# A change to a kernel

A Trainium2 kernel in raw Bass. Each change is traced through the code before it is run; then its result is given, and at the end why.

## The inputs

From the reference program:

~~~python
D_MODEL = 1024
BATCH = 1
SEQ = 512
DEPTH = 1
POOL_WIDTH = D_MODEL // 2
POOL_WINDOWS = (2, 4, 8, 16)
N_POOL_GROUPS = len(POOL_WINDOWS)
POOL_GROUP = POOL_WIDTH // N_POOL_GROUPS
HEAD_DIM = 64
N_HEADS = (D_MODEL // 2) // HEAD_DIM
N_KV = 2
HEADS_PER_KV = N_HEADS // N_KV
Q_WIDTH = N_HEADS * HEAD_DIM
KV_WIDTH = N_KV * HEAD_DIM
CMP_STRIDE = 16
CMP_BLOCK = 2 * CMP_STRIDE
CMP_HIDDEN = 4 * HEAD_DIM
SLC_BLOCK = 64
N_SELECT = 16
WINDOW = 512
Q_BLOCK = SLC_BLOCK
ALIBI_MAX = 8.0
MIX_SIZES = (POOL_WIDTH, Q_WIDTH, KV_WIDTH, KV_WIDTH, KV_WIDTH, KV_WIDTH, KV_WIDTH, KV_WIDTH, 3 * N_HEADS, 2 * D_MODEL)
MIX_IN = sum(MIX_SIZES)
V_SLOTS = (3, 5, 7)
D_FF = 2816
ALPHA = (2.0 * DEPTH) ** 0.25
BETA = (8.0 * DEPTH) ** -0.25
LN_EPS = 1e-5
NEG = -1e30
FORCE = 1e9
kernel_name = 'hybrid_pool_nsa_macaron_block'
~~~

The reference program's inputs, by name, type and shape:

~~~text
x: float32 [1, 512, 1024]
c: float32 [1, 1024]
ln_in_g: float32 [1024]
ln_in_b: float32 [1024]
w_ada: float32 [1, 1024, 9216]
b_ada: float32 [1, 9216]
ffn1_w_in: float32 [1, 1024, 5632]
ffn1_w_out: float32 [1, 2816, 1024]
ln1_g: float32 [1, 1024]
ln1_b: float32 [1, 1024]
w_mix_in: float32 [1, 1024, 3864]
pool_w: float32 [1, 4, 128, 128]
pool_scale: float32 [1, 512]
cmp_pos_k: float32 [1, 32, 64]
cmp_k_w1: float32 [1, 2048, 256]
cmp_k_w2: float32 [1, 256, 64]
cmp_pos_v: float32 [1, 32, 64]
cmp_v_w1: float32 [1, 2048, 256]
cmp_v_w2: float32 [1, 256, 64]
w_branch_a: float32 [1, 512, 1024]
w_branch_b: float32 [1, 512, 1024]
w_mix_out: float32 [1, 1024, 1024]
ln2_g: float32 [1, 1024]
ln2_b: float32 [1, 1024]
ffn2_w_in: float32 [1, 1024, 5632]
ffn2_w_out: float32 [1, 2816, 1024]
ln3_g: float32 [1, 1024]
ln3_b: float32 [1, 1024]
~~~

## The kernel

This version passes the check below. Parts that the changes do not touch are left out, as marked.

~~~python
import math
from contextlib import ExitStack
import numpy as np
import concourse.bass as bass
from concourse import mybir
F32 = mybir.dt.float32
F32R = mybir.dt.float32r
ALU = mybir.AluOpType
ACT = mybir.ActivationFunctionType
AX = mybir.AxisListType
P = 128
D = 1024
T = 512
KT = D // P
TT = T // P
F = 2816
FT = F // P
HEADS, HEAD = 8, 64
GROUPS = 2
HPG = HEADS // GROUPS
STRIDE = 16
N_CMP = T // STRIDE - 1
CROWS = 32 + N_CMP
CPAD = 32
HID_T = 2
PAIRS = 16
WINDOWS = (2, 4, 8, 16)
NEG = -1e30
EPS = 1e-5
ALPHA = 2.0 ** 0.25
GELU_A, GELU_B = math.sqrt(2.0 / math.pi), 0.044715
OUT_SPLIT = (8, 7, 7)
IN_PANELS = 2 * FT
OUT_PANELS = 3 * KT
MIX = ["kc", "vc", "u0", "u1", "u2", "u3", "gate", "q0", "q1", "q2", "q3", "kslc", "kwin",
       "vslc", "vwin", "poolw"]
MIX8 = [n for n in MIX if n != "poolw"]
B_FFN1 = 0
B_MIX = B_FFN1 + IN_PANELS + OUT_PANELS
B_BRANCH = B_MIX + len(MIX)
B_MIXOUT = B_BRANCH + 3 * KT
B_FFN2 = B_MIXOUT + KT
N_PANELS = B_FFN2 + IN_PANELS + OUT_PANELS
assert B_MIX % 4 == 0 and B_FFN2 % 4 == 0
C_BADA, C_LNG, C_LNB, C_PSCALE, C_C = 0, 72, 104, 136, 140
N_COLS = 148
LNS = 4
P_OFF = [0, 128, 384, 768]
P_LEN = 1280
PAIR_UNITS = [(j, br) for j in range(HPG) for br in range(2)]
NPU = len(PAIR_UNITS)
TURNS = [(0, (0, 1)), (1, (0, 1)), (2, (0,)), (2, (1,)), (3, (0,)), (3, (1,))]
TURN_BANK = [4, 5, 7]
PT_T = 3 * P
PT_LEN = 13 * P
O_BANK = 6
FIRST = 6
FIRST_LOADS = [("p", 0), ("a", 0), ("a", 1), ("a", 2), ("a", 3), ("p", 1), ("a", 4), ("a", 5), ("p", 2), ("a", 6),
               ("a", 7), ("p", 3), ("p", 4), ("p", 5), ("p", 6)]
FIRST_SPLITS = [[2], [3], [4], [5], [], [6], [], []]
AHEAD = 4
FIRST_BANK = [6, 7, 4, 5, 6, 7, 6, 7]
POOL_NORM = 5
LAST_ORDER = [0, 1, 5, 2, 3, 6, 4, 7]
SBUF_BASE = 16512
O_X = SBUF_BASE
O_HHI = O_X + 4 * KT * T
O_HLO = O_HHI + 4 * KT * T
O_RAW = O_HLO + 4 * KT * T
O_WHI = O_RAW + 2 * 4096
O_WLO = O_WHI + 4 * 4096
O_ADARAW = O_WLO + 4 * 4096
O_ACC = O_ADARAW + 3 * 2048
O_SCR = O_ACC + 3 * 4096
O_REGION = O_SCR + 4 * 2048
O_CONST = O_REGION + 2 * FT * 4 * T
def need(eng, sem, value):
    if not isinstance(value, int) or value > 0:
        eng.wait_ge(sem, value)
def build(nc, xT, cols, ada_w, ada1, ffn_in, ffn_out, mix_w, pool_w, branch_w, mixout_w,
          w1, w2, pos, ident_in, dist_in, cbias_in, cmask_in, icnt_in, out):
    with ExitStack() as ctx:
        def at(name, shape, offset, dt=F32):
            return nc.alloc_sbuf_tensor_at(name, shape, dt, offset=offset)
        ctx.enter_context(nc.sbuf_tensor("whole", [P, 53200], F32))
        X = at("X", [P, KT, T], O_X)
# ... lines 87 to 92 left out
        acc = at("acc", [P, 3, 1024], O_ACC)
        scr = at("scr", [P, 4, T], O_SCR)
        hbuf = at("hbuf", [P, KT, T], O_REGION + 20480)
        act_hi = at("act_hi", [P, FT, T], O_REGION, F32R)
        act_lo = at("act_lo", [P, FT, T], O_REGION + FT * 2048, F32R)
        ada_first = [at(f"ada_first{k}", [P, KT, 2 * P], O_REGION + (8192 * k if k < 2 else 20480 + 8192 * k))
                     for k in range(KT)]
        R = O_REGION
        cpad = at("cpad", [P, KT, 32], R + 86016)
        arow = at("arow", [P, KT, 2 * P], O_ACC)
        sqsum = at("sqsum", [P, T], R + 16384)
        pick = at("pick", [P, 2], R + 89088)
        first_b = at("first_b", [P, 8], R + 89600)
        qT = at("qT", [P, 4, T], R)
        kT = at("kT", [P, 2, T], R + 8192)
        V = at("V", [P, 2, TT, P], R + 12288)
        vT = at("vT", [P, 2, T], R + 16384)
        w1v = at("w1v", [P, PAIRS, 256], R)
        blocks = at("blocks", [P, 4, PAIRS // 2, 64], R + 20480)
        PT = at("PT", [P, 2, 2, PT_LEN], O_ADARAW)
        Pr = at("Pr", [P, 2, 2, P_LEN], R + 20480)
        pads = at("pads", [P, 4, 528], R + 30720)
        hidden = at("hidden", [P, 4, 64], R + 39168)
        cbias = at("cbias", [P, TT, HEADS, N_CMP], R + 40960)
        PcT = at("PcT", [P, GROUPS, T], R + 40960)
        dist = at("dist", [P, T], R + 45056)
        abias = [at("abias0", [P, 2, T], R + 47104), at("abias1", [P, 2, T], R + 16384)]
        Pc = at("Pc", [P, TT, HEADS, CPAD], R + 51200)
        cmask = at("cmask", [P, TT, CPAD], R + 55296)
        G = at("G", [P, TT, 24], R + 55808)
        nmax = at("nmax", [P, 64], R + 56192)
        psumv = at("psumv", [P, 64], R + 56448)
        pscl = at("pscl", [P, 64], R + 56704)
        cst = at("cst", [P, 3, 32], R + 56960)
        pool_hi = at("pool_hi", [P, 4, T], R + 57344, F32R)
        pool_lo = at("pool_lo", [P, 4, T], R + 65536, F32R)
        o_hi = at("o_hi", [P, 4, T], R + 73728, F32R)
        o_lo = at("o_lo", [P, 4, T], R + 81920, F32R)
        w1k = at("w1k", [P, PAIRS, 256], R + 73728)
        mixed_hi = at("mixed_hi", [P, KT, T], R, F32R)
        mixed_lo = at("mixed_lo", [P, KT, T], R + 16384, F32R)
        tab = at("tab", [P, 2, 2, T], R + 32768)
        o = O_CONST
        ident = at("ident", [P, P], o)
        ones = at("ones", [P, P], o + 512)
        VC = at("VC", [P, P], o + 1024)
# ... lines 139 to 141 left out
        cact = at("cact", [P, 8], o + 2624)
        posv = at("posv", [P, 2, PAIRS], o + 2688)
        w2s = at("w2s", [P, 2, HID_T, HEAD], o + 2816)
        icnt = at("icnt", [P, 4, 16], o + 3840)
# ... lines 146 to 149 left out
        psum = ctx.enter_context(nc.psum_tensor("psum", [P, 8, T], F32))
        def bank(n, w=T):
            return psum[:, n, 0:w]
        def sem(name):
            return ctx.enter_context(nc.semaphore(name))
# ... lines 155 to 222 left out
        cmp_act = sem("cmp_act")
# ... lines 224 to 254 left out
        ADA_BASE = {1: 0, "mix": 48, 2: 96}
        N_ADA = {1: 6, "mix": 6, 2: 2}
        ADA_CHUNK = {1: 2, "mix": 5, 2: 8}
        ADA_SLOT = {1: [0, 0, 0], "mix": [16, 16, 16], 2: [32, 32, 32]}
        def ada_slot_count(phase, step, q):
            per = 2 if N_ADA[phase] == 6 else 1
            return ADA_SLOT[phase][q % 3] + per * step + q // 3 + 1
        def in_base(n):
            return B_FFN1 if n == 1 else B_FFN2
        def chunk_base(n):
            return 0 if n == 1 else FT
        @block.sync
        def _(sp):
            def panel(p, src, width=1024, slot=None):
                need(sp, split_done, p - 1)
                sp.dma_start(raw[:, slot, 0:width], src).then_inc(raw_landed[slot], 16)
            def ada_unit(phase, step, q):
                u = ADA_BASE[phase] + N_ADA[phase] * step + q
                need(sp, ada_used, u - (2 if N_ADA[phase] == 6 else 1))
                col = (ADA_CHUNK[phase] + q // 2) * 1024 + (q % 2) * 512
                sp.dma_start(ada_raw[:, q % 3, :], ada_w[step, :, col:col + 512]).then_inc(
                    ada_landed[q % 3], 16)
            def feed_forward(n):
                base = in_base(n)
                def step(it, with_ada, with_panels=True):
                    for j in range(4):
                        c = 2 * it + 2 + j // 2
                        if with_panels:
                            panel(base + 4 * it + 4 + j, ffn_in[n - 1, c, j % 2, :, :], slot=j % 2)
                        if with_ada:
                            per = N_ADA[n]
                            for q in ([0, 1], [2], [3, 4], [5])[j]:
                                if q < per:
                                    ada_unit(n, it, q)
# ... lines 289 to 322 left out
            def branch_panel(i):
                m, j = divmod(i, 3)
                if m < KT:
                    src = branch_w[m, :, :] if j == 2 else mix_w[k8 + 2 * m + j, :, :]
                    panel(B_BRANCH + i, src, slot=(B_BRANCH + i) % 2)
# ... lines 328 to 344 left out
        def _(gp):
            gp.memset(ones[:, :], 1.0).then_inc(memset_done, 1)
            gp.memset(cpad[:, :, :], 0.0).then_inc(memset_done, 1)
            def split(p, slot):
                gp.wait_ge(split_hi, p + 1)
                gp.tensor_tensor(w_lo[:, slot, :], raw[:, slot % 2, :], w_hi[:, slot, :].bitcast(F32),
                                 ALU.subtract).then_inc(split_done, 1)
# ... lines 352 to 364 left out
            def alibi(j):
                if j >= 2:
                    gp.wait_ge(shifted, 16 * (j - 1))
                if j == 1:
                    gp.wait_ge(v_turned, 2)
                for hd in range(2):
                    gp.tensor_scalar(abias[j % 2][:, hd, :], dist[:, :], 2.0 ** -(HPG * hd + j + 1), None,
                                     ALU.mult).then_inc(bias_made, 1)
            def normalize(u):
                gp.wait_ge(scales_made, 2 * u + 1)
                for t in range(TT - 1):
                    for hd in range(2):
                        n = 8 * u + 2 * t + hd
                        pr = Pr[:, u % 2, hd, P_OFF[t]:P_OFF[t] + P * (t + 1)]
                        gp.tensor_scalar(pr, pr, pscl[:, n:n + 1], None, ALU.mult).then_inc(probs_pool, 1)
# ... lines 380 to 404 left out
            for m in range(POOL_NORM, KT):
                gp.wait_ge(rows_copied, 2 * 1 + 1)
                gp.tensor_tensor(X[:, m, :], X[:, m, :], scr[:, 2, :], ALU.mult).then_inc(pool_scaled, 1)
                gp.wait_ge(rows_copied, 2 * 1 + 2)
                gp.wait_ge(pool_scaled, m - POOL_NORM + 1)
                gp.tensor_tensor(X[:, m, :], X[:, m, :], scr[:, 3, :], ALU.subtract).then_inc(xhat_pool, 1)
        @block.tensor
        def _(pe):
            def product(o_, wslot, kk, xh, xl, first, last):
                ws = slice(kk * P, (kk + 1) * P)
                pe.matmul(o_, w_hi[:, wslot, ws], xh, start=first, stop=False)
                pe.matmul(o_, w_hi[:, wslot, ws], xl, start=False, stop=False)
                return pe.matmul(o_, w_lo[:, wslot, ws], xh, start=False, stop=last)
            def panel_over_h(p, wslot, b, h_wait=None):
                pe.wait_ge(split_done, p + 1)
                for k in range(KT):
                    if h_wait is not None:
                        pe.wait_ge(h_split, h_wait + k + 1)
                    ins = product(bank(b), wslot, k, h_hi[:, k, :], h_lo[:, k, :], k == 0, k == KT - 1)
                ins.then_inc(panels_used, 1)
            def turn_modulation(s, b, taken):
                need(pe, ada_taken, taken)
                for m in range(8):
                    ins = pe.transpose(psum[:, b + m // 4, (m % 4) * P:(m % 4) * P + P],
                                       acc[:, s, m * P:(m + 1) * P], ident[:, :])
                ins.then_inc(ada_cols, 1)
            def first_modulation_rows(k):
                b = FIRST_BANK[k]
                pe.wait_ge(ada0_landed[k], 16)
                if k == 0:
                    pe.wait_ge(cpad_made, 1)
                if k >= AHEAD:
                    pe.wait_ge(first_mod, k - AHEAD + 1 if k < 6 else k - 1)
                for r in range(KT):
                    q = r % 4
                    ins = pe.matmul(psum[32 * q:32 * q + 32, b, 0:2 * P], cpad[:, r, :],
                                    ada_first[k][:, r, :], start=(r < 4), stop=(r >= 4))
                ins.then_inc(first_rows, 1)
            def first_modulation_cols(k):
                b = FIRST_BANK[k]
                pe.wait_ge(first_rows_taken, k + 1)
                for i in range(2):
                    ins = pe.matmul(psum[:, b, 2 * P + 2 * i:2 * P + 2 * i + 2], arow[:, k, P * i:P * i + P],
                                    ones[:, 0:2], start=True, stop=True)
                ins.then_inc(first_cols, 1)
            def first_norm():
                for m in range(KT):
                    if m % 2 == 0:
                        pe.wait_ge(x_landed[m // 2], 16)
                    q = 32 * (m % 2)
                    pe.matmul(psum[q:q + 32, 0, :], ones[:, 0:32], X[:, m, :], start=(m < 2), stop=(m >= 6))
                    pe.wait_ge(x_squared if m % 2 else sq_done, m // 2 + 1)
                    ins = pe.matmul(psum[64 + q:96 + q, 0, :], ones[:, 0:32], hbuf[:, m, :],
                                    start=(m < 2), stop=(m >= 6))
                ins.then_inc(x_summed, 1)
            def first_norm_columns():
                pe.wait_ge(pick_made, 5)
                pe.wait_ge(x_sums_taken, 1)
                for t in range(TT):
                    ins = pe.matmul(psum[:, 1, 2 * t:2 * t + 2], sqsum[:, t * P:(t + 1) * P], pick[:, :],
                                    start=True, stop=True)
                ins.then_inc(x_stats, 1)
            def first_norm_row(i):
                pe.wait_ge(stats_small, i + 1)
                for t in range(TT):
                    ins = pe.matmul(psum[:, 2 + i, t * P:(t + 1) * P], st[:, (0, 5)[i], t:t + 1].broadcast_to([P, P]),
                                    ident[:, :], start=True, stop=True)
                ins.then_inc(rows_ready, 1)
            def norm_stats(L):
                for i, added in enumerate((s_added, q_added)):
                    pe.wait_ge(added, 7 * L)
                    for t in range(TT):
                        ins = pe.transpose(psum[:, 6 + i, t * P:(t + 1) * P],
                                           scr[:, i, t * P:(t + 1) * P], ident[:, :])
                    ins.then_inc(stats_ready, 1)
                for i in range(2):
                    pe.wait_ge(rows_made, 2 * L - 1 + i)
                    pe.matmul(bank(6 + i), ones[:, :], scr[:, i, :], start=True, stop=True).then_inc(rows_ready, 1)
            def feed_forward(n):
                base, cb = in_base(n), chunk_base(n)
                def chunk(it, c2, b, taken=None):
                    c = 2 * it + c2
                    need(pe, hidden_made, cb + c - 1 if taken is None else taken)
                    for gu in range(2):
                        panel_over_h(base + 2 * c + gu, 2 * c2 + gu, b + gu)
# ... lines 490 to 550 left out
                first_modulation_rows(k)
                first_modulation_cols(k)
            feed_forward(1)
            pidx = {name: B_MIX + i for i, name in enumerate(MIX)}
            def k8_panel(name, h_wait=None):
                n = MIX8.index(name)
                b = n % 2
                if n in (2, 3):
                    pe.wait_ge(kv_blocks, 4 * (n - 1))
                if n > 3:
                    pe.wait_ge(act_evac, n - 3)
                p = pidx[name]
                panel_over_h(p, p % 4, b, h_wait)
            k8_panel("kc", 8)
            for name in ("vc", "u0", "u1", "u2", "u3"):
                k8_panel(name)
            pe.wait_ge(mixc_landed, 16 * 5)
            pe.wait_ge(kv_blocks, 8)
            for kv in range(2):
                for i in range(PAIRS):
                    half = i // 8
                    ins = pe.matmul(psum[0:CROWS, 2, 256 * kv:256 * kv + 256],
                                    blocks[:, 2 * kv + half, i % 8, half:half + CROWS], (w1k, w1v)[kv][:, i, :],
                                    start=(i == 0), stop=(i == PAIRS - 1))
            ins.then_inc(cmp_hidden, 1)
            k8_panel("gate")
            pe.wait_ge(cmp_act, 1)
            for n in range(4):
                ins = pe.transpose(psum[:, 3, 64 * n:64 * n + CROWS], scr[0:CROWS, 0, P * n:P * n + P],
                                   ident[0:CROWS, 0:CROWS])
            ins.then_inc(cmp_turned, 1)
            k8_panel("q0")
            pe.wait_ge(cmp_hidden_T, 1)
            for g in range(GROUPS):
                for kt in range(HID_T):
                    pe.matmul(psum[64 * g:64 * g + 64, 2, 0:N_CMP], w2s[:, 0, kt, :],
                              hidden[:, kt, 32 * g:32 * g + N_CMP], start=(kt == 0), stop=(kt == 1))
            for g in range(GROUPS):
                for kt in range(HID_T):
                    ins = pe.matmul(psum[0:31, 2, 64 + 64 * g:128 + 64 * g],
                                    hidden[:, 2 + kt, 32 * g:32 * g + N_CMP], w2s[:, 1, kt, :],
                                    start=(kt == 0), stop=(kt == 1))
            ins.then_inc(cmp_kv, 1)
            pe.wait_ge(act_evac, MIX8.index("gate") - 1)
            for t in range(TT):
                ins = pe.transpose(psum[:, 4, P * t:P * t + P], vT[:, 0, t * P:(t + 1) * P], ident[:, :])
            ins.then_inc(gates_T, 1)
            for name in ("q1", "q2", "q3"):
                k8_panel(name)
            pe.wait_ge(cmp_kv_taken, 2)
            pe.wait_ge(act_evac, MIX8.index("q3") - 1)
            for t in range(TT):
                for j in range(HPG):
                    col = ((t % 2) * HPG + j) * 2 * N_CMP
                    ins = pe.matmul(psum[:, 6 + t // 2, col:col + 2 * N_CMP], qT[:, j, t * P:(t + 1) * P],
                                    kcB[:, :], start=True, stop=True)
                if t % 2:
                    ins.then_inc(cmp_scored, 1)
            k8_panel("kslc")
# ... lines 610 to 763 left out
        def _(act):
            chain = [0]
            def link(ins):
                chain[0] += 1
                ins.then_inc(act_chain, 1)
                act.wait_ge(act_chain, chain[0])
            def split(p, slot, filled):
                act.wait_ge(raw_landed[slot % 2], 16 * filled)
                need(act, panels_used, p - 3)
                act.activation(w_hi[:, slot, :], raw[:, slot % 2, :], ACT.Copy).then_inc(split_hi, 1)
            todo = [0]
            def split_before(used):
                while todo[0] < min(used + 3, N_PANELS):
                    p = todo[0]
                    split(p, p % 4, p // 2 + 1)
                    todo[0] += 1
            def wait_used(used):
                split_before(used)
                act.wait_ge(panels_used, used)
            def square(L, m):
                act.wait_ge(z_done, 8 * (L - 1) + m + 1)
                if m >= 2:
                    act.wait_ge(q_added, 7 * (L - 1) + max(m - 2, 1))
                act.activation(scr[:, 2 + m % 2, :], X[:, m, :], ACT.Square).then_inc(sq_done, 1)
            def first_row(k):
                act.wait_ge(first_rows, k + 1)
                act.activation(arow[:, k, :], psum[:, FIRST_BANK[k], 0:2 * P],
                               ACT.Copy).then_inc(first_rows_taken, 1)
            def norm(L):
# ... lines 793 to 798 left out
                if L == 3:
                    for i in range(2):
                        act.wait_ge(rows_ready, 2 * L + i + 1)
                        act.activation(scr[:, 2 + i, :], bank(6 + i), ACT.Copy).then_inc(rows_copied, 1)
                if L:
                    act.wait_ge(mod_ready, L + 1)
                if L < 3:
                    def make_h(m):
                        act.wait_ge(xhat_done, 8 * L + m + 1)
                        if L == 0:
                            act.wait_ge(first_mod, m + 1)
                        act.activation(hbuf[:, m, :], X[:, m, :], ACT.Identity,
                                       bias=mod[:, 1, m:m + 1], scale=mod[:, 0, m:m + 1]).then_inc(h_made, 1)
                    def make_hi(m):
                        act.wait_ge(h_made, 8 * L + m)
                        act.activation(h_hi[:, m, :], hbuf[:, m, :], ACT.Copy).then_inc(h_hi_done, 1)
                    if L == 0:
                        act.wait_ge(scaled, 1)
                        act.activation(scr[:, 2, :], bank(2), ACT.Copy).then_inc(rows_copied, 1)
                        act.wait_ge(xhat_done, 1)
                        act.wait_ge(first_mod, 1)
                        act.activation(h_hi[:, 0, :], X[:, 0, :], ACT.Identity,
                                       bias=mod[:, 1, 0:1], scale=mod[:, 0, 0:1]).then_inc(h_hi_done, 1)
                        act.activation(scr[:, 3, :], bank(3), ACT.Copy).then_inc(rows_copied, 1)
                        split(1, 1, 1)
                        todo[0] = 2
# ... lines 825 to 853 left out
            def feed_forward(n):
                base, cb = in_base(n), chunk_base(n)
                def chunk(it, c2, b=None):
                    c = 2 * it + c2
                    if not (isinstance(c, int) and c == 0):
                        act.wait_ge(hidden_made, cb + c)
                        act.activation(act_hi[:, c - 1, :] if isinstance(c, int) else
                                       act_hi[:, bass.ds(c - 1, 1), :].rearrange("p o t -> p (o t)"),
                                       scr[:, 1 - c2, :], ACT.Copy).then_inc(act_hi_done, 1)
                    if b is None:
                        split(base + 2 * c + 3, (2 * c2 + 3) % 4, base // 2 + c + 2)
# ... lines 865 to 885 left out
                act.wait_ge(hidden_made, cb + FT)
                act.activation(act_hi[:, FT - 1, :], scr[:, (FT - 1) % 2, :], ACT.Copy).then_inc(act_hi_done, 1)
            act.dma_start(colv[:, :], cols[:, :]).then_inc(cols_landed, 16)
            act.dma_start(ident[:, :], ident_in[:, :]).then_inc(const_landed, 16)
            act.dma_start(posv[:, :, :], pos[:, :, :]).then_inc(const_landed, 16)
            act.dma_start(w2s[:, :, :, :], w2[:, :, :, :]).then_inc(const_landed, 16)
            act.dma_start(icnt[:, :, :], icnt_in[:, :, :]).then_inc(const_landed, 16)
            act.wait_ge(cols_landed, 16)
# ... lines 894 to 905 left out
            act.wait_ge(panels_used, B_MIX)
            act.dma_start(w1k[:, :, :], w1[0, :, :, :]).then_inc(mixc_landed, 16)
            act.dma_start(w1v[:, :, :], w1[1, :, :, :]).then_inc(mixc_landed, 16)
            act.dma_start(cbias[:, :, :, :], cbias_in[:, :, :, :]).then_inc(mixc_landed, 16)
            act.dma_start(cmask[:, :, :], cmask_in[:, :, :]).then_inc(mixc_landed, 16)
            act.dma_start(dist[:, :], dist_in[:, :]).then_inc(mixc_landed, 16)
            norm(1)
            def taken(name):
                return B_MIX + MIX.index(name) + 1
            def k8_bank(name):
                return MIX8.index(name) % 2
            for g in range(4):
                wait_used(taken(f"u{g}"))
                if g == 0:
                    act.wait_ge(pool_delta, 1)
                if g >= 2:
                    act.wait_ge(pool_delta, g)
                act.activation(pads[:, g % 2, 16:528], bank(k8_bank(f"u{g}")), ACT.Copy).then_inc(act_evac, 1)
                if g >= 1:
                    act.wait_ge(pool_delta, g + 1)
                    act.activation(pool_hi[:, g - 1, :], pads[:, 2 + (g - 1) % 2, 16:528],
                                   ACT.Copy).then_inc(pool_hi_done, 1)
            act.wait_ge(pool_delta, 5)
            act.activation(pool_hi[:, 3, :], pads[:, 3, 16:528], ACT.Copy).then_inc(pool_hi_done, 1)
            act.wait_ge(cmp_hidden, 1)
            hb = psum[0:CROWS, 2, :]
            sq = scr[0:CROWS, 1, :]
            act.activation(sq, hb, ACT.Square).then_inc(cmp_sq, 1)
            act.wait_ge(cmp_arg, 1)
            act.activation(sq, sq, ACT.Tanh, scale=GELU_A).then_inc(cmp_tanh, 1)
            wait_used(taken("gate"))
            act.activation(vT[:, 0, :], bank(k8_bank("gate")), ACT.Tanh, scale=0.5).then_inc(act_evac, 1)
            wait_used(taken("q0"))
            act.activation(qT[:, 0, :], bank(k8_bank("q0")), ACT.Copy, scale=HEAD ** -0.5).then_inc(act_evac, 1)
            for j in range(1, 4):
                wait_used(taken(f"q{j}"))
                act.activation(qT[:, j, :], bank(k8_bank(f"q{j}")), ACT.Copy, scale=HEAD ** -0.5).then_inc(act_evac, 1)
            act.wait_ge(cmp_shifted, 1)
            act.activation(Pc[:, :, :, 0:N_CMP], Pc[:, :, :, 0:N_CMP], ACT.Exp).then_inc(cmp_exp, 1)
            for br, name in enumerate(("kslc", "kwin")):
                wait_used(taken(name))
                act.activation(kT[:, br, :], bank(k8_bank(name)), ACT.Copy).then_inc(act_evac, 1)
            def exps(u, t):
                for hd in range(2):
                    n = 8 * u + 2 * t + hd
                    act.wait_ge(shifted, n + 1)
                    pr = Pr[:, u % 2, hd, P_OFF[t]:P_OFF[t] + P * (t + 1)]
                    act.activation(pr, pr, ACT.Exp, bias=nmax[:, n:n + 1], scale=-1.0,
                                   accum_out=psumv[:, n:n + 1]).then_inc(exp_done, 1)
            def take_turned(u, i):
                if u >= 2:
                    act.wait_ge(o_made, u - 1)
                act.wait_ge(turned, 6 * u + i + 1)
                t, heads = TURNS[i]
                w = P * (t + 1)
                dst = PT[:, u % 2, heads[0]:heads[-1] + 1, PT_T * t:PT_T * t + w]
                src = bank(TURN_BANK[i % 3], w * len(heads)).rearrange("p (h c) -> p h c", c=w)
                act.activation(dst, src, ACT.Copy).then_inc(turned_act, 1)
            def take_heads(j):
                act.wait_ge(o_made, 2 * j + 2)
                act.activation(o_hi[:, j, :], bank(O_BANK), ACT.Copy).then_inc(o_hi_done, 1)
# ... lines 967 to 1013 left out
        def _(dve):
            chain = [0]
            def link(ins):
                chain[0] += 1
                ins.then_inc(dve_chain, 1)
                dve.wait_ge(dve_chain, chain[0])
            def sums(L, m):
                if m == 0:
                    return
                if m > 1:
                    dve.wait_ge(s_added, 7 * (L - 1) + m - 1)
                dve.wait_ge(z_done, 8 * (L - 1) + m + 1)
                a = X[:, 0, :] if m == 1 else scr[:, 0, :]
                dve.tensor_tensor(scr[:, 0, :], a, X[:, m, :], ALU.add).then_inc(s_added, 1)
            def squares(L, m):
                if m == 0:
                    return
                dve.wait_ge(sq_done, KT // 2 + 8 * (L - 1) + m + 1)
                if m > 1:
                    dve.wait_ge(q_added, 7 * (L - 1) + m - 1)
                a = scr[:, 2, :] if m == 1 else scr[:, 1, :]
                dve.tensor_tensor(scr[:, 1, :], a, scr[:, 2 + m % 2, :], ALU.add).then_inc(q_added, 1)
            def modulation(b, chunk):
                for i in range(2):
                    ins = dve.tensor_reduce(colp[:, 4 * i:4 * i + 4],
                                            bank(b + i).rearrange("p (m c) -> p m c", c=P), AX.X, ALU.add)
                link(ins)
                dve.tensor_tensor(ada[:, 8 * chunk:8 * chunk + 8], colp[:, 0:8],
                                  colv[:, C_BADA + 8 * chunk:C_BADA + 8 * chunk + 8],
                                  ALU.add).then_inc(ada_taken, 1)
            def norm_columns(L):
                g = colv[:, C_LNG + 8 * L:C_LNG + 8 * L + 8]
                b = colv[:, C_LNB + 8 * L:C_LNB + 8 * L + 8]
                if L < 3:
# ... lines 1048 to 1053 left out
                    dve.tensor_scalar(mod[:, 3, :], b, ALPHA, None, ALU.mult)
                    dve.tensor_tensor(mod[:, 1, :], mod[:, 1, :], sh, ALU.add).then_inc(mod_ready, 1)
                else:
                    dve.tensor_scalar(mod[:, 2, :], g, 1.0, None, ALU.mult)
                    dve.tensor_scalar(mod[:, 3, :], b, 1.0, None, ALU.mult).then_inc(mod_ready, 1)
            def norm(L):
# ... lines 1060 to 1066 left out
                else:
# ... lines 1068 to 1076 left out
                    link(dve.scalar_tensor_tensor(st[:, 3, :], st[:, 6, :], 1.0 / D, st[:, 2, :], ALU.mult, ALU.subtract))
                dve.tensor_scalar(st[:, 3, :], st[:, 3, :], 0.0, EPS, ALU.max, ALU.add).then_inc(var_done, 1)
                dve.wait_ge(std_done, L + 1)
                link(dve.reciprocal(st[:, 5, :], st[:, 4, :]))
# ... lines 1081 to 1111 left out
            def norm_tiles(L):
                for m in range((POOL_NORM if L == 3 else KT) + 1):
                    normalize_tile(L, m)
            def ada_unit(phase, step, q):
# ... lines 1116 to 1124 left out
                else:
                    dve.wait_ge(ada_used, u - N_ADA[phase] + 1)
                    dve.scalar_tensor_tensor(a, ada_raw[:, q % 3, :], sc, a, ALU.mult, ALU.add).then_inc(ada_used, 1)
            def feed_forward(n):
                base, cb = in_base(n), chunk_base(n)
                def lo(c, b):
                    dve.wait_ge(act_hi_done, cb + c + 1)
                    if isinstance(c, int):
                        hi, lo_ = act_hi[:, c, :], act_lo[:, c, :]
                    else:
                        hi = act_hi[:, bass.ds(c, 1), :].rearrange("p o t -> p (o t)")
                        lo_ = act_lo[:, bass.ds(c, 1), :].rearrange("p o t -> p (o t)")
                    dve.tensor_tensor(lo_, scr[:, b, :], hi.bitcast(F32), ALU.subtract).then_inc(act_split, 1)
                def chunk(it, c2, with_ada, b=None):
                    c = 2 * it + c2
# ... lines 1140 to 1143 left out
                    dve.scalar_tensor_tensor(scr[:, c2, :], scr[:, c2, :], 1.0, bank(b0),
                                             ALU.add, ALU.mult).then_inc(gated, 1)
                    per = N_ADA[n] // 2
                    units = range(per * c2, per * c2 + per) if with_ada else ()
# ... lines 1148 to 1151 left out
                    dve.wait_ge(panels_used, base + (FIRST if b is not None and b < FIRST else 2 * c + 2))
                    dve.tensor_tensor(scr[:, c2, :], scr[:, c2, :], bank(b0 + 1), ALU.mult).then_inc(hidden_made, 1)
                    if b is not None:
                        for q in units:
# ... lines 1156 to 1167 left out
            def residual(L, gate_chunk, factor, used):
# ... lines 1169 to 1171 left out
                for m in range(KT):
# ... lines 1173 to 1187 left out
                    dve.scalar_tensor_tensor(X[:, m, :], bank(y_bank + m % 2), mod[:, 4, m:m + 1], X[:, m, :],
                                             ALU.mult, ALU.add).then_inc(z_done, 1)
                    sums(L, m)
                squares(L, KT - 1)
# ... lines 1192 to 1209 left out
            def first_columns(k):
                dve.wait_ge(first_cols, k + 1)
                shift_, scale_ = psum[:, FIRST_BANK[k], 2 * P:2 * P + 1], psum[:, FIRST_BANK[k], 2 * P + 2:2 * P + 3]
                link(dve.scalar_tensor_tensor(mod[:, 5, k:k + 1], scale_, first_b[:, k:k + 1], b0[:, k:k + 1],
                                              ALU.add, ALU.mult))
                dve.scalar_tensor_tensor(mod[:, 0, k:k + 1], scale_, first_b[:, k:k + 1], g0[:, k:k + 1],
                                         ALU.add, ALU.mult)
                dve.scalar_tensor_tensor(mod[:, 1, k:k + 1], shift_, colv[:, C_BADA + k:C_BADA + k + 1],
                                         mod[:, 5, k:k + 1], ALU.add, ALU.add).then_inc(first_mod, 1)
            def first_low(k):
                dve.wait_ge(h_hi_done, k + 1)
                dve.tensor_tensor(h_lo[:, k, :], hbuf[:, k, :], h_hi[:, k, :].bitcast(F32),
                                  ALU.subtract).then_inc(h_split, 1)
            def first_tile(m):
                if m == 0:
                    dve.wait_ge(rows_ready, 1)
                else:
                    dve.wait_ge(rows_copied, 2)
                dve.tensor_tensor(X[:, m, :], X[:, m, :], scr[:, 2, :] if m else bank(2),
                                  ALU.subtract).then_inc(scaled, 1)
                if m == 0:
                    dve.wait_ge(rows_ready, 2)
                dve.wait_ge(scaled, m + 1)
                dve.tensor_tensor(X[:, m, :], X[:, m, :], scr[:, 3, :] if m else bank(3),
                                  ALU.mult).then_inc(xhat_done, 1)
            norm(0)
# ... lines 1236 to 1238 left out
            dve.wait_ge(first_mod, 1)
            link(dve.tensor_scalar(hbuf[:, 0, :], X[:, 0, :], mod[:, 0, 0:1], mod[:, 1, 0:1], ALU.mult, ALU.add))
            first_low(0)
            first_columns(1)
# ... lines 1243 to 1245 left out
            for m in range(1, KT):
                if m + 1 < KT:
                    first_tile(m + 1)
                first_low(m)
                if m - 1 + AHEAD < KT:
                    first_columns(m - 1 + AHEAD)
            feed_forward(1)
            ob1 = B_FFN1 + IN_PANELS
            residual(1, 2, 0.25, lambda m: ob1 + 3 * m + 3)
            norm(1)
            norm_tiles(1)
            def taken(name):
                return B_MIX + MIX.index(name) + 1
            dve.wait_ge(h_split, 16)
            for i in range(4):
                ins = dve.memset(pads[:, i, 0:16], 0.0)
            ins.then_inc(pool_delta, 1)
            dve.memset(Pc[:, :, :, N_CMP:CPAD], 0.0)
            for kv, name in enumerate(("kc", "vc")):
                dve.wait_ge(panels_used, taken(name))
                for half in range(2):
                    for r in range(2):
                        for g in range(GROUPS):
                            src = psum[64 * g:64 * g + 64, kv, r:T:2].rearrange("p (n i) -> p i n", i=8)
                            dst = blocks[64 * r:64 * r + 64, 2 * kv + half, :, 32 * g:32 * g + 32]
                            pp = posv[64 * r:64 * r + 64, kv:kv + 1, 8 * half:8 * half + 8]\
                                .rearrange("p o i -> p i o").broadcast_to([64, 8, 32])
                            ins = dve.tensor_tensor(dst, src, pp, ALU.add)
                            if r == 1:
                                ins.then_inc(kv_blocks, 1)
            for g, w in enumerate(WINDOWS):
                dve.wait_ge(act_evac, g + 1)
                u = pads[:, g % 2, :]
                s = pads[:, 2 + g % 2, :]
                if g >= 2:
                    dve.wait_ge(pool_split, g - 1)
                link(dve.tensor_tensor(s[:, 1:528], u[:, 1:528], u[:, 0:527], ALU.add))
                step = 2
                cur, oth = s, scr[:, 2:4, :].rearrange("p a t -> p (a t)")
                while step < w:
                    lo_ = 2 * step - 1
                    link(dve.tensor_tensor(oth[:, lo_:528], cur[:, lo_:528], cur[:, lo_ - step:528 - step], ALU.add))
                    cur, oth = oth, cur
                    step *= 2
                head = cst[:, g % 2, 0:16]
                link(dve.tensor_tensor(head, cur[:, 16:32], icnt[:, g, :], ALU.mult))
                link(dve.scalar_tensor_tensor(s[:, 16:528], cur[:, 16:528], 1.0 / w, u[:, 16:528],
                                              ALU.mult, ALU.subtract))
                dve.tensor_tensor(s[:, 16:32], head, u[:, 16:32], ALU.subtract).then_inc(pool_delta, 1)
                if g >= 1:
                    dve.wait_ge(pool_hi_done, g)
                    dve.tensor_tensor(pool_lo[:, g - 1, :], pads[:, 2 + (g - 1) % 2, 16:528],
                                      pool_hi[:, g - 1, :].bitcast(F32), ALU.subtract).then_inc(pool_split, 1)
            dve.wait_ge(pool_hi_done, 4)
            dve.tensor_tensor(pool_lo[:, 3, :], pads[:, 3, 16:528],
                              pool_hi[:, 3, :].bitcast(F32), ALU.subtract).then_inc(pool_split, 1)
            hb = psum[0:CROWS, 2, :]
            sq = scr[0:CROWS, 1, :]
            dve.wait_ge(cmp_sq, 1)
            link(dve.tensor_scalar(sq, sq, GELU_B, 1.0, ALU.mult, ALU.add))
            dve.tensor_tensor(sq, sq, hb, ALU.mult).then_inc(cmp_arg, 1)
            dve.memset(kcB[:, :], 0.0)
            dve.wait_ge(cmp_tanh, 1)
            dve.scalar_tensor_tensor(scr[0:CROWS, 0, :], sq, 1.0, hb, ALU.add, ALU.mult).then_inc(cmp_act, 1)
            dve.wait_ge(cmp_turned, 1)
            dve.tensor_copy(hidden[:, :, 0:CROWS], psum[:, 3, 0:256].rearrange("p (n c) -> p n c", c=64)[:, :, 0:CROWS])\
               .then_inc(cmp_hidden_T, 1)
            dve.wait_ge(cmp_kv, 1)
            for g in range(GROUPS):
                rows = slice(64 * g, 64 * g + 64)
                ins = dve.tensor_scalar(kcB[rows, N_CMP * g:N_CMP * g + N_CMP], psum[rows, 2, 0:N_CMP], 0.5, None, ALU.mult)
            ins.then_inc(cmp_kv_taken, 1)
            for r in range(4):
                ins = dve.tensor_scalar(VC[32 * r:32 * r + 31, :], psum[0:31, 2, 64:192], 0.5, None, ALU.mult)
            ins.then_inc(cmp_kv_taken, 1)
            dve.wait_ge(gates_T, 1)
            gt = psum[:, 4, :].rearrange("p (t c) -> p t c", c=P)[:, :, 0:24]
            dve.tensor_scalar(G[:, :, :], gt, 0.5, 0.5, ALU.mult, ALU.add).then_inc(gates_taken, 1)
            Pv = Pc[:, :, :, 0:N_CMP]
            dve.wait_ge(mixc_landed, 16 * 5)
            for t in range(TT):
                dve.wait_ge(cmp_scored, t // 2 + 1)
                col = (t % 2) * HEADS * N_CMP
                src = psum[:, 6 + t // 2, col:col + HEADS * N_CMP].rearrange("p (j g n) -> p g j n", g=2, n=N_CMP)
                last = dve.tensor_tensor(Pc[:, t, :, 0:N_CMP].rearrange("p (g j) n -> p g j n", g=2), src,
                                         cbias[:, t, :, :].rearrange("p (g j) n -> p g j n", g=2), ALU.add)
            link(last)
            link(dve.tensor_reduce(cst[:, 0, :], Pv, AX.X, ALU.max))
            def over_blocks(v, t):
                return v[:, 8 * t:8 * t + 8].rearrange("p (h o) -> p h o", o=1).broadcast_to([P, 8, N_CMP])
            for t in range(TT):
                ins = dve.tensor_tensor(Pc[:, t, :, 0:N_CMP], Pc[:, t, :, 0:N_CMP], over_blocks(cst[:, 0, :], t), ALU.subtract)
            ins.then_inc(cmp_shifted, 1)
            dve.wait_ge(cmp_exp, 1)
            link(dve.tensor_reduce(cst[:, 1, :], Pv, AX.X, ALU.add))
            link(dve.reciprocal(cst[:, 1, :], cst[:, 1, :]))
            dve.wait_ge(gates_taken, 1)
# ... lines 1343 to 1380 left out
            def take_turned(u, i):
                if u >= 2:
                    dve.wait_ge(o_made, u - 1)
                dve.wait_ge(turned, 6 * u + i + 1)
                t, heads = TURNS[i]
                w = P * (t + 1)
                dst = PT[:, u % 2, heads[0]:heads[-1] + 1, PT_T * t:PT_T * t + w]
                src = bank(TURN_BANK[i % 3], w * len(heads)).rearrange("p (h c) -> p h c", c=w)
                dve.tensor_copy(dst, src).then_inc(turned_dve, 1)
            def take_heads(j):
                dve.wait_ge(o_hi_done, j + 1)
                dve.tensor_tensor(o_lo[:, j, :], bank(O_BANK), o_hi[:, j, :].bitcast(F32),
                                  ALU.subtract).then_inc(o_split, 1)
# ... lines 1394 to 1426 left out
            def mixed_lo_part(m):
                dve.wait_ge(br_hi, m + 1)
                dve.tensor_tensor(mixed_lo[:, m, :], tab[:, m % 2, 0, :], mixed_hi[:, m, :].bitcast(F32),
                                  ALU.subtract).then_inc(br_split, 1)
            for m in range(KT):
# ... lines 1432 to 1435 left out
                for q in range(2):
                    dve.wait_ge(br_tanh, 2 * m + q + 1)
                    dve.scalar_tensor_tensor(tab[:, m % 2, q, :], tab[:, m % 2, q, :], 1.0, bank(b + 2 + q),
                                             ALU.add, ALU.mult).then_inc(br_gated, 1)
                dve.wait_ge(br_gated, 2 * m + 2)
                dve.tensor_tensor(tab[:, m % 2, 0, :], tab[:, m % 2, 0, :], tab[:, m % 2, 1, :],
                                  ALU.add).then_inc(br_mixed, 1)
                mixed_lo_part(m)
            residual(2, 5, 0.5, lambda m: B_MIXOUT + m + 1)
# ... lines 1445 to 1451 left out
def _tiles(w):
    K, N = w.shape
    return np.ascontiguousarray(w.reshape(K // P, P, N // P, P).transpose(2, 1, 0, 3)).reshape(N // P, P, K)
# ... lines 1455 to 1473 left out
    at = {f"u{g}": np.arange(P) + P * g for g in range(4)}
# ... lines 1475 to 1477 left out
        at[n] = np.arange(P) + kv0 + P * i
# ... lines 1479 to 1483 left out
def kernel(**inputs):
# ... lines 1485 to 1487 left out
    def column(v):
        return v.reshape(-1, P).T
# ... lines 1490 to 1497 left out
    def ffn_in(w):
        panels = np.stack([_tiles(w[:, :F]), _tiles(w[:, F:])], axis=1).reshape(2 * FT, P, KT, P)
        first = panels[:FIRST].transpose(2, 0, 1, 3).reshape(FIRST, KT, P, P).transpose(0, 2, 1, 3)
        return np.concatenate([first, panels[FIRST:]]).reshape(FT, 2, P, D)
# ... lines 1502 to 1517 left out
    ins = {}
    for name in arrays:
        arrays[name] = np.ascontiguousarray(arrays[name])
        ins[name] = nc.dram_tensor(f"in_{name}", arrays[name].shape, F32, kind="ExternalInput").ap()
    out = nc.dram_tensor("out_0", (KT, P, T), F32, kind="ExternalOutput").ap()
# ... lines 1523 to 1528 left out
~~~

## The check

Each version is built for the chip and then run in the instruction-level simulator with its race detector on. The run must end, and the outputs must be finite and agree with the reference within bounds. A version can fail by a data race, a semaphore race, a deadlock, NaN or inf, wrong values, a read of memory that it has not written, or a refusal by the build. The simulator fills memory that was never written with NaN and refuses most reads of bytes that still belong to an earlier tile.

## Change 1, to the kernel above

~~~diff
--- before.py
+++ after.py
@@ -20,7 +20,6 @@
 HPG = HEADS // GROUPS
 STRIDE = 16
 N_CMP = T // STRIDE - 1
-CROWS = 32 + N_CMP
 CPAD = 32
 HID_T = 2
 PAIRS = 16
@@ -108,7 +107,7 @@
         V = at("V", [P, 2, TT, P], R + 12288)
         vT = at("vT", [P, 2, T], R + 16384)
         w1v = at("w1v", [P, PAIRS, 256], R)
-        blocks = at("blocks", [P, 4, PAIRS // 2, 64], R + 20480)
+        blocks = at("blocks", [P, 4 * 512 + 1], R + 20480)
         PT = at("PT", [P, 2, 2, PT_LEN], O_ADARAW)
         Pr = at("Pr", [P, 2, 2, P_LEN], R + 20480)
         pads = at("pads", [P, 4, 528], R + 30720)
@@ -566,29 +565,28 @@
                 k8_panel(name)
             pe.wait_ge(mixc_landed, 16 * 5)
             pe.wait_ge(kv_blocks, 8)
-            for kv in range(2):
-                for i in range(PAIRS):
-                    half = i // 8
-                    ins = pe.matmul(psum[0:CROWS, 2, 256 * kv:256 * kv + 256],
-                                    blocks[:, 2 * kv + half, i % 8, half:half + CROWS], (w1k, w1v)[kv][:, i, :],
-                                    start=(i == 0), stop=(i == PAIRS - 1))
+            for i in range(PAIRS):
+                half = i // 8
+                for kv in range(2):
+                    first = 512 * (2 * kv + half) + 64 * (i % 8) + half
+                    ins = pe.matmul(psum[64 * kv:64 * kv + 64, 2, 0:256], blocks[:, first:first + 64],
+                                    (w1k, w1v)[kv][:, i, :], start=(i == 0), stop=(i == PAIRS - 1))
             ins.then_inc(cmp_hidden, 1)
             k8_panel("gate")
             pe.wait_ge(cmp_act, 1)
-            for n in range(4):
-                ins = pe.transpose(psum[:, 3, 64 * n:64 * n + CROWS], scr[0:CROWS, 0, P * n:P * n + P],
-                                   ident[0:CROWS, 0:CROWS])
+            for kt in range(HID_T):
+                ins = pe.transpose(psum[:, 3, P * kt:P * kt + P], scr[:, 0, P * kt:P * kt + P], ident[:, :])
             ins.then_inc(cmp_turned, 1)
             k8_panel("q0")
             pe.wait_ge(cmp_hidden_T, 1)
             for g in range(GROUPS):
                 for kt in range(HID_T):
                     pe.matmul(psum[64 * g:64 * g + 64, 2, 0:N_CMP], w2s[:, 0, kt, :],
-                              hidden[:, kt, 32 * g:32 * g + N_CMP], start=(kt == 0), stop=(kt == 1))
+                              hidden[:, 2 * kt, 32 * g:32 * g + N_CMP], start=(kt == 0), stop=(kt == 1))
             for g in range(GROUPS):
                 for kt in range(HID_T):
                     ins = pe.matmul(psum[0:31, 2, 64 + 64 * g:128 + 64 * g],
-                                    hidden[:, 2 + kt, 32 * g:32 * g + N_CMP], w2s[:, 1, kt, :],
+                                    hidden[:, 2 * kt + 1, 32 * g:32 * g + N_CMP], w2s[:, 1, kt, :],
                                     start=(kt == 0), stop=(kt == 1))
             ins.then_inc(cmp_kv, 1)
             pe.wait_ge(act_evac, MIX8.index("gate") - 1)
@@ -928,8 +926,8 @@
             act.wait_ge(pool_delta, 5)
             act.activation(pool_hi[:, 3, :], pads[:, 3, 16:528], ACT.Copy).then_inc(pool_hi_done, 1)
             act.wait_ge(cmp_hidden, 1)
-            hb = psum[0:CROWS, 2, :]
-            sq = scr[0:CROWS, 1, :]
+            hb = psum[:, 2, 0:256]
+            sq = scr[:, 1, 0:256]
             act.activation(sq, hb, ACT.Square).then_inc(cmp_sq, 1)
             act.wait_ge(cmp_arg, 1)
             act.activation(sq, sq, ACT.Tanh, scale=GELU_A).then_inc(cmp_tanh, 1)
@@ -1261,13 +1259,15 @@
                 ins = dve.memset(pads[:, i, 0:16], 0.0)
             ins.then_inc(pool_delta, 1)
             dve.memset(Pc[:, :, :, N_CMP:CPAD], 0.0)
+            dve.memset(blocks[:, 4 * 512:], 0.0)
             for kv, name in enumerate(("kc", "vc")):
                 dve.wait_ge(panels_used, taken(name))
                 for half in range(2):
                     for r in range(2):
                         for g in range(GROUPS):
                             src = psum[64 * g:64 * g + 64, kv, r:T:2].rearrange("p (n i) -> p i n", i=8)
-                            dst = blocks[64 * r:64 * r + 64, 2 * kv + half, :, 32 * g:32 * g + 32]
+                            dst = blocks[64 * r:64 * r + 64, 0:4 * 512].rearrange("p (n i c) -> p n i c", n=4, c=64)\
+                                [:, 2 * kv + half, :, 32 * g:32 * g + 32]
                             pp = posv[64 * r:64 * r + 64, kv:kv + 1, 8 * half:8 * half + 8]\
                                 .rearrange("p o i -> p i o").broadcast_to([64, 8, 32])
                             ins = dve.tensor_tensor(dst, src, pp, ALU.add)
@@ -1299,16 +1299,16 @@
             dve.wait_ge(pool_hi_done, 4)
             dve.tensor_tensor(pool_lo[:, 3, :], pads[:, 3, 16:528],
                               pool_hi[:, 3, :].bitcast(F32), ALU.subtract).then_inc(pool_split, 1)
-            hb = psum[0:CROWS, 2, :]
-            sq = scr[0:CROWS, 1, :]
+            hb = psum[:, 2, 0:256]
+            sq = scr[:, 1, 0:256]
             dve.wait_ge(cmp_sq, 1)
             link(dve.tensor_scalar(sq, sq, GELU_B, 1.0, ALU.mult, ALU.add))
             dve.tensor_tensor(sq, sq, hb, ALU.mult).then_inc(cmp_arg, 1)
             dve.memset(kcB[:, :], 0.0)
             dve.wait_ge(cmp_tanh, 1)
-            dve.scalar_tensor_tensor(scr[0:CROWS, 0, :], sq, 1.0, hb, ALU.add, ALU.mult).then_inc(cmp_act, 1)
+            dve.scalar_tensor_tensor(scr[:, 0, 0:256], sq, 1.0, hb, ALU.add, ALU.mult).then_inc(cmp_act, 1)
             dve.wait_ge(cmp_turned, 1)
-            dve.tensor_copy(hidden[:, :, 0:CROWS], psum[:, 3, 0:256].rearrange("p (n c) -> p n c", c=64)[:, :, 0:CROWS])\
+            dve.tensor_copy(hidden[:, :, :].rearrange("p n c -> p (n c)"), psum[:, 3, 0:256])\
                .then_inc(cmp_hidden_T, 1)
             dve.wait_ge(cmp_kv, 1)
             for g in range(GROUPS):
~~~

### Trace

1. Hunks in order:
 - `CROWS` is deleted.
 - `blocks` goes from `[P, 4, 8, 64]` to flat `[P, 2049]` at R + 20480.
 - The first compression product writes partitions 64·kv of bank 2, columns 0:256, with kv as the inner loop.
 - The second product indexes `hidden` by `2 * kt` and `2 * kt + 1`.
 - ACT `hb`/`sq` become 128 partitions by 256 columns.
 - A DVE memset of `blocks[:, 2048:]` is added, and the DVE destination becomes a rearranged view.
 - DVE `hb`/`sq`, the GELU end and the `hidden` copy take the new shapes.
 - No semaphore and no wait is altered.

2. Space. `blocks` takes 2049·4 = 8196 bytes, R + 20480 to R + 28676. The next buffer in use at that time, `pads`, starts at R + 30720. `w1v` ends at R + 16384, and `w1k` lies at R + 73728. The extra column falls in a free gap.

3. Who else holds bytes R + 28672 to 28676? `hbuf` (R + 20480 to R + 36864) covers them. Its last readers in norm(1) are the ACT copies to `h_hi` and the subtractions behind `h_split`. The memset follows `dve.wait_ge(h_split, 16)` in DVE order, the same wait that guards `pads`, also inside `hbuf`. `Pr` overlays the bytes later, when attention scores are shifted, and that work descends from the products that `cmp_hidden` ends. No overlap in time.

4. Does the memset reach PE? It carries no increment, but it precedes the `blocks` additions on the DVE queue, which is strict FIFO, and each DVE operation drains the pipe before a waiting successor starts. `kv_blocks` rises once for each (kv, half, g) at r = 1: 2·2·2 = 8. PE waits `pe.wait_ge(kv_blocks, 8)`. The unsignalled r = 0 additions rely on the same later completion. Ordered.

5. The destination view. `blocks[64r:64r+64, 0:2048]` with n=4, c=64 gives i = 8, strides 512, 64, 1. The selection is [64, 8, 32]. The source is 256 columns as (n i) with i=8, so n=32, viewed [64, 8, 32]; `pp` is [64, 8, 32]. Shapes agree, and partitions are only in dim 0. Over kv, half, r and g, all 2048 columns on all 128 partitions are written.

6. The stationary windows, `first = 512(2kv+half)+64(i%8)+half`:
 - i=0, kv=0: 0:64. kv=1: 1024:1088.
 - i=8, kv=0: 513:577. Rows 0..30 are columns 1..31 of group 0, row 31 is column 32, rows 32..62 are columns 33..63, and row 63 is the next block's column 0.
 - i=15, kv=0: 961:1025; column 1024 is kv=1 data, finished by the wait for 8.
 - i=15, kv=1: 1985:2049; column 2048 is the memset zero.

 The end is exactly 2049, so nothing is out of bounds or unwritten. Rows 31 and 63 of each half are mixed but finite. Every wanted row n or 32+n, n ≤ 30, has the old operand.

7. Is the output legal? Stationary is 128×64, moving 128×256, output 64 partitions at 0 or 64 in one bank. Starting at 64 with 64 columns is the same placement as `psum[64 * g:64 * g + 64, 2, 0:N_CMP]`. An odd start column is still a multiple of 4 bytes.

8. Two accumulation groups are open together in bank 2. Does the kv=1 start wipe kv=0? The Trainium skill's PSUM page gives a start's cleared region as the bank times the quadrants written. kv=0 covers quadrants 0 and 1, kv=1 covers 2 and 3, so the regions are disjoint. Each sees start at i=0 and stop at i=15. The same page says different column tiles may access one bank at the same time; only different row tiles may not, and both products use all 128 rows. The numbers hold.

9. The signal. `ins.then_inc(cmp_hidden, 1)` sits on the last matmul, i=15, kv=1. The skill's TensorE page says MATMULs complete in program order, so the kv=0 half is finished too. Intervening PE work before the readers' next signal uses bank 0 (`gate`, index 6). ACT's read of `hb` in bank 2 comes before DVE's through `cmp_sq`.

10. Newly touched partitions 63..127 of bank 2 and `scr` 0/1: is an older reader left? Norm(1) used `scr` 0 and 1 and its rows over all partitions, and `h_split` reaching 16 depends on its completed tiles. PE waited for h tiles in `k8_panel("kc", 8)`. The pooling scratch is `scr[:, 2:4, :]`. The old code wrote partitions 0..62 of the same slots at the same points. The printed users leave nothing pending on the upper half; inner norm lines are left out.

11. GELU shapes: Square, the affine step, multiply, Tanh and the final operation are all [128, 256]. Each DVE operation has at most one PSUM input, `hb`. All 128 rows of bank 2 columns 0:256 were written, so no NaN enters. Result: `scr[:, 0, 0:256]`, row 64kv+32g+n, column hidden unit.

12. The transposes. Inputs are `scr[:, 0, 128kt:128kt+128]` with the full identity, output bank 3 columns 128kt:128kt+128. Column = 128kt + 64kv + 32g + n. Both column blocks lie in the written 0:256, so no unwritten column is turned. `pe.wait_ge(cmp_act, 1)` still precedes them.

13. The copy. `hidden` flattened is 256 columns, so index 2kt+kv, inner 32g+n. Was the old order 2kv+kt retained by any reader? K reads `hidden[:, 2 * kt, ...]` and V reads `hidden[:, 2 * kt + 1, ...]`; both match kv 0 and 1. They stop at column 62, so junk columns 31 and 63 never enter.

14. Reuse of bank 2 for `cmp_kv`: PE waits `cmp_hidden_T`, which DVE issues after its last `hb` read; ACT's `hb` read ended before `cmp_sq`. The new starts clear only finished groups. Every printed use of `CROWS` is replaced; unseen lines cannot be checked.

15. Weighing. No step left a fault. The riskiest accesses are column 2048, closed by `dve.memset(blocks[:, 4 * 512:], 0.0)` ahead of the eight `kv_blocks` increments, and the interleaved groups, closed by disjoint quadrants. The forecast is a pass, with a small remainder for builder rules on the new views.

Verdict before the run: it passes the check (chance of passing: 94 in 100).

### Result

The version passed the check. It also gave the right result on a Trainium2 chip.

## Why change 1 passed

A near version read memory that it had not written, or went out of bounds:

~~~text
RuntimeError: Attempt to read data for sbuf tensor blocks_flat_80 (id: 38) accessed memory that's potentially conflicting with
  - blocks_79 (line 83, 
~~~

From that version to this one:

~~~diff
--- before.py
+++ after.py
@@ -108,6 +108,5 @@
         vT = at("vT", [P, 2, T], R + 16384)
         w1v = at("w1v", [P, PAIRS, 256], R)
-        blocks = at("blocks", [P, 4, PAIRS // 2, 64], R + 20480)
-        blocks_flat = at("blocks_flat", [P, 4 * 512 + 1], R + 20480)
+        blocks = at("blocks", [P, 4 * 512 + 1], R + 20480)
         PT = at("PT", [P, 2, 2, PT_LEN], O_ADARAW)
         Pr = at("Pr", [P, 2, 2, P_LEN], R + 20480)
@@ -571,5 +570,5 @@
                 for kv in range(2):
                     first = 512 * (2 * kv + half) + 64 * (i % 8) + half
-                    ins = pe.matmul(psum[64 * kv:64 * kv + 64, 2, 0:256], blocks_flat[:, first:first + 64],
+                    ins = pe.matmul(psum[64 * kv:64 * kv + 64, 2, 0:256], blocks[:, first:first + 64],
                                     (w1k, w1v)[kv][:, i, :], start=(i == 0), stop=(i == PAIRS - 1))
             ins.then_inc(cmp_hidden, 1)
@@ -1261,5 +1260,5 @@
             ins.then_inc(pool_delta, 1)
             dve.memset(Pc[:, :, :, N_CMP:CPAD], 0.0)
-            dve.memset(blocks_flat[:, 4 * 512:], 0.0)
+            dve.memset(blocks[:, 4 * 512:], 0.0)
             for kv, name in enumerate(("kc", "vc")):
                 dve.wait_ge(panels_used, taken(name))
@@ -1268,5 +1267,6 @@
                         for g in range(GROUPS):
                             src = psum[64 * g:64 * g + 64, kv, r:T:2].rearrange("p (n i) -> p i n", i=8)
-                            dst = blocks[64 * r:64 * r + 64, 2 * kv + half, :, 32 * g:32 * g + 32]
+                            dst = blocks[64 * r:64 * r + 64, 0:4 * 512].rearrange("p (n i c) -> p n i c", n=4, c=64)\
+                                [:, 2 * kv + half, :, 32 * g:32 * g + 32]
                             pp = posv[64 * r:64 * r + 64, kv:kv + 1, 8 * half:8 * half + 8]\
                                 .rearrange("p o i -> p i o").broadcast_to([64, 8, 32])
~~~

The easiest place to break was the window that runs past one block. For half 1, i=15, kv=1, `first` is 512·3 + 448 + 1 = 1985, so the read covers columns 1985 to 2048. Column 2048 lies outside the 2048 data columns. It is written by `dve.memset(blocks[:, 4 * 512:], 0.0)`. All other columns come from the sixteen additions, and `pe.wait_ge(kv_blocks, 8)` orders them.

The near version had the same windows but two tensors at R + 20480. The additions wrote `blocks`, while the matmul read `blocks_flat[:, first:first + 64]`, whose only printed write was the memset of its last column. The message refuses a read of `blocks_flat_80` as conflicting with `blocks_79`: the bytes still counted as the other tensor's. That rule comes from the message and the stated check. Here one declaration, `[P, 4 * 512 + 1]`, serves the memset, the additions through `rearrange`, and the matmul, so reader and writer share a name.

The two groups in bank 2 hold by the PSUM page's rule: a start clears the bits of a bank only in the quadrants written. kv=0 writes quadrants 0 and 1, kv=1 writes 2 and 3. The chip run of this version gave the right result. No chip run of the near version is shown.

The trace in hindsight. The forecast was right. Step 6 decided the bounds: recounted, its windows 0:64, 1024:1088, 513:577, 961:1025 and 1985:2049 are correct. Step 5 has all 2048 columns written, and step 8 closes the interleaved groups. No step that the verdict rests on is false. Step 3 has one slip: it puts `pads` inside `hbuf`, but `pads` runs from R + 30720 to R + 39168 and `hbuf` ends at R + 36864, so only its first part lies inside; the order after `h_split` is not affected. The trace never states that writer and reader must use one tensor name, the point the near version failed on; step 5 covers it only by finding the writes under `blocks`. Steps 3 and 10 rest partly on left-out norm lines. The result settles the doubt in step 15 about builder rules on the new views, and the upper-half reuse in step 10 for this run.

To carry over. When a change reads a buffer through windows that cross its old block bounds, check the last window's end against the shape, and check that every byte read was written under the same tensor name, not under a second allocation at that offset.
